# A change to a kernel

A Trainium2 kernel in Tile for eight cores. Each change is traced through the code before it is run; then its result is given, and at the end why.

## The inputs

From the reference program:

~~~python
D_MODEL = 1024
BATCH = 1
SEQ = 256
DEPTH = 1
CHUNK = 64
MEM_LEN = 256
CONV_DIM = D_MODEL
CONV_WIDTH = 3
SB_HEADS = 16
SB_HEAD_DIM = 64
SB_DIM = SB_HEADS * SB_HEAD_DIM
SB_BLOCK = 128
X_HEADS = 4
X_HEAD_DIM = 256
X_DIM = X_HEADS * X_HEAD_DIM
N_BRANCH = 3
D_FF = 4 * D_MODEL
EPS = 1e-6
IN_SPLITS = [CONV_DIM, CONV_DIM, CONV_DIM, SB_DIM, SB_DIM, SB_DIM, X_DIM, N_BRANCH * D_MODEL]
IN_COLS = int(sum(IN_SPLITS))
DEPTH_2 = 2
FOX_HEADS = 8
FOX_HEAD_DIM = 64
FOX_WIDTH = FOX_HEADS * FOX_HEAD_DIM
RET_HEADS = 4
RET_HEAD_DIM = 128
RET_WIDTH = RET_HEADS * RET_HEAD_DIM
MIX_WIDTH = FOX_WIDTH + RET_WIDTH
IN_COLS_2 = 3 * FOX_WIDTH + FOX_HEADS + 4 * RET_WIDTH
D_FF_2 = 4 * D_MODEL
Q_BLOCK = 128
RET_CHUNK = 128
ROPE_BASE = 10000.0
LN_EPS = 1e-5
GN_EPS = 1e-5
DEEPNORM_ALPHA = (2 * DEPTH_2) ** 0.25
DEEPNORM_BETA = (8 * DEPTH_2) ** -0.25
_drawn_inputs = setup_float32
def setup_float32(seed=0):
    out = dict(first_inputs(seed))
    for name, value in second_inputs(seed + 1).items():
        if name != "x":
            out[name + "_2"] = value
    return out
def setup_float32(seed=0):
    import zlib
    import numpy as np
    out = dict(_drawn_inputs(seed))
    spreads = {}
    factors = {'g_mix': 2.689,
     'g_mem': 8.0,
     'q_norm_g': 8.0,
     'k_norm_g': 8.0,
     'g_mlp': 3.034,
     'ret_gn_g_2': 8.0}
    for name, (base, spread) in spreads.items():
        noise = np.random.default_rng([zlib.crc32(name.encode()), seed]).standard_normal(out[name].shape)
        drawn = base * np.exp(spread * noise) if base else spread * noise
        out[name] = __import__('jax').numpy.asarray(drawn.astype(out[name].dtype))
    for name, factor in factors.items():
        out[name] = (out[name] * factor).astype(out[name].dtype)
    return out
def setup_inputs():
    return {k: jnp.asarray(v).astype(jnp.bfloat16) for k, v in setup_float32(0).items()}
~~~

## The kernel

This version passes the check below. Parts that the changes do not touch are left out, as marked.

~~~python
import numpy as np
from concourse import mybir
import concourse.bass as bass
A8 = ("core_a", "core_b", "hbm")
BF = mybir.dt.bfloat16
HF = mybir.dt.float16
F32 = mybir.dt.float32
ACT = mybir.ActivationFunctionType
OP = mybir.AluOpType
AX = mybir.AxisListType
ALPHA = (2 * 2) ** 0.25
def input_shard_spec():
    col = (None, None, A8)
    return {
        "w_conv_out": col, "w_sb_out": col, "w_x_out": col, "w_out": col,
        "w_up": col, "w_down": (None, A8, None),
        "w_out_2": col, "w_ff1_2": col, "w_ff2_2": (None, A8, None),
        "conv_w": col, "g_mlp": (None, A8), "b_forget_2": (None, A8),
        "ret_gn_g_2": (None, ("core_a", "core_b"), "hbm"),
    }
def _consts():
    i = np.arange(128)
# ... lines 23 to 56 left out
def kernel(tc, ins, outs):
# ... lines 58 to 60 left out
    G = [list(range(8))]
# ... lines 62 to 70 left out
    with es:
# ... lines 72 to 77 left out
        pm = es.enter_context(tc.tile_pool(name="pm", bufs=4, space=bass.MemoryType.PSUM))
        pa = es.enter_context(tc.tile_pool(name="pa", bufs=4, space=bass.MemoryType.PSUM))
        def W(name, shape, dt=BF, tag=None):
            return wp.tile(shape, dt, name=name, tag=tag or name)
        def T(name, shape, dt=F32, bufs=None, tag=None):
            if tag is None:
                if dt == F32 and list(shape) == [128, 256]:
                    tag, bufs = "f256", 8
                elif dt == F32 and shape[-1] in (384, 512) or list(shape) == [128, 2, 256] and dt == F32:
                    tag, bufs = "f512", 4
                elif shape[-1] <= 2:
                    bufs = bufs or 2
                else:
                    bufs = min(bufs or 2, 2)
            return tp.tile(shape, dt, name=name, tag=tag or name, **({"bufs": bufs} if bufs else {}))
        cnt = [0]
        def PM(shape, dt=F32):
            cnt[0] += 1
            return pm.tile(shape, dt, name="pm%d" % cnt[0], tag="mm")
        def PA(shape, dt=F32):
            cnt[0] += 1
            return pa.tile(shape, dt, name="pa%d" % cnt[0], tag="acc")
        def R(name, shape, dt=HF, tag=None):
            return ap_.tile(shape, dt, name=name, tag=tag or name)
        V, S, P, gp, sy = nc.vector, nc.scalar, nc.tensor, nc.gpsimd, nc.sync
        Uag = [R("uag%d" % i, [128, 8, 256]) for i in range(3)]
        Mag = R("mag", [128, 8, 256])
# ... lines 105 to 108 left out
        def halves(t):
            v = t[:].rearrange("p (h r) f -> p h (r f)", h=2)
            return [v[:, h, :].rearrange("p (b t) -> p b t", b=8) for h in range(2)]
        X1h, X2h, PAh = halves(X1ag), [halves(Uag[2]), halves(Uag[0])], halves(PAg)
        MXh = halves(Mag)
        HS = [slice(0, 128), slice(128, 256)]
        pid = sy.partition_id()
        hd = pid // 2
        odd = pid % 2
        vec1 = W("vec1", [64, 128])
        vec2 = W("vec2", [32, 128])
# ... lines 120 to 122 left out
        xt = T("xt", [128, 2, 1024], BF, bufs=4, tag="b4")
        xv = ins["x"][0].rearrange("(a p) n -> p a n", p=128)
        cbb = W("cbb", [128, 384])
        S.dma_start(out=xt[:, 0, :], in_=xv[:, 0, :])
        gp.dma_start(out=vec1[0:8, :], in_=ins["g_mix"][0].rearrange("(k p) -> k p", p=128))
        S.dma_start(out=cbb[:, 0:128], in_=cbb_d[:, 0:128])
        S.dma_start(out=xt[:, 1, :], in_=xv[:, 1, :])
        S.dma_start(out=cbb[:, 128:384], in_=cbb_d[:, 128:384])
        cb = W("cb", [128, 768], HF)
        gp.dma_start(out=cb[:], in_=ch_d[:, :])
        vecm = W("vecm", [8, 128])
        gp.dma_start(out=vecm[:], in_=ins["g_mem"][0].rearrange("(k p) -> k p", p=128))
        ident_b, foxneg, sbneg = cbb[:, 0:128], cbb[:, 128:256], cbb[:, 256:384]
        ident, ones_h, mask01, tri, nones, perm = [cb[:, i * 128:(i + 1) * 128] for i in range(6)]
        rows = {"g_mix": (0, 0), "g_mem": (2, 0)}
        nr = [8, 0]
        def vrow(name, ap, n, grp, w=128, eng=gp):
            vec = (vec1, vec2)[grp]
            eng.dma_start(out=vec[nr[grp]:nr[grp] + n, 0:w], in_=ap)
            rows[name] = (grp, nr[grp])
            nr[grp] += n
        vrow("qn", ins["q_norm_g"][0].rearrange("(k p) -> k p", p=128), 2, 0)
        vrow("kn", ins["k_norm_g"][0].rearrange("(k p) -> k p", p=128), 2, 0)
        vrow("conv_w", ins["conv_w"][0], 3, 0)
        vrow("g_mlp", ins["g_mlp"][:, :], 1, 0)
        gp.dma_start(out=sel[:], in_=sel_d[:, :])
        w_in = ins["w_in"][0]
        def wsl(name, src, c0, n, eng=sy):
            t = W(name, [128, 8, n], tag={"w_sq": "s2a", "w_sk": "s2b", "w_sv": "s3", "w_ch": "s2c"}.get(name))
            eng.dma_start(out=t[:], in_=src[:, bass.ds(c0, n)].rearrange("(k p) n -> p k n", p=128))
            return t
        w_sq = wsl("w_sq", w_in, 3072 + pid * 128, 128)
        w_sk = wsl("w_sk", w_in, 4096 + pid * 128, 128)
        mt = T("mt", [128, 2, 1024], BF, bufs=4, tag="b4")
        mv_ = ins["mem"][0].rearrange("(a p) n -> p a n", p=128)
        sy.dma_start(out=mt[:], in_=mv_)
        w_sv = wsl("w_sv", w_in, 5120 + pid * 128, 128)
        w_k = wsl("w_k", ins["w_mem_kv"][0], hd * 256, 256)
        w_xq = wsl("w_xq", w_in, 6144 + hd * 256, 256)
        w_v = wsl("w_v", ins["w_mem_kv"][0], 1024 + pid * 128, 128)
        w_ch = wsl("w_ch", w_in, pid * 128, 128)
        w_cc = wsl("w_cc", w_in, 2048 + pid * 128, 128)
        w_cb = wsl("w_cb", w_in, 1024 + pid * 128, 128)
        w_g = [wsl("w_g%d" % i, w_in, 7168 + 1024 * i + pid * 128, 128) for i in range(3)]
        xl = T("xl", [128, 2, 128], BF, bufs=1)
        sy.dma_start(out=xl[:], in_=ins["x"][0][:, bass.ds(pid * 128, 128)].rearrange("(a p) n -> p a n", p=128))
        def wout(name, src, tag=None):
            t = W(name, [128, 8, 128], tag=tag)
            sy.dma_start(out=t[:], in_=src.rearrange("(p j) n -> p j n", p=128))
            return t
        def gate(t):
            gp.memset(t[0:1, 0, 0:1], 0.0)
        def wup(name, src, tag):
            t = W(name, [128, 8, 512], tag=tag)
            gate(t)
            for h in range(2):
                sy.dma_start(out=t[:, :, h * 256:(h + 1) * 256], in_=src[:, h * 256:(h + 1) * 256].rearrange("(p j) n -> p j n", p=128))
            return t
        def wdown(name, src, tag):
            t = W(name, [128, 4, 1024], tag=tag)
            gate(t)
            for h in range(2):
                sy.dma_start(out=t[:, :, h * 512:(h + 1) * 512], in_=src[:, h * 512:(h + 1) * 512].rearrange("(k p) n -> p k n", p=128))
            return t
        w_yo = {}
        for i in (1, 2, 0):
            w_yo[i] = wout("w_yo%d" % i, ins[("w_conv_out", "w_sb_out", "w_x_out")[i]][0])
        w_o = W("w_o", [128, 8, 128])
        w_up = W("w_up", [128, 8, 512], tag="wup_a")
        def load_up(h, q):
            c, j = slice(h * 256, (h + 1) * 256), slice(q * 4, q * 4 + 4)
            gp.memset(w_up[0:1, q * 4, h * 256:h * 256 + 1], 0.0)
            sy.dma_start(out=w_up[:, j, c], in_=ins["w_up"][0][:, c].rearrange("(p j) n -> p j n", p=128)[:, j, :])
        gbr = W("gbr", [1, 256])
        bf = W("bf", [1, 2])
        gnr = W("gnr", [2, 128])
        raws = [W("gbraw%d" % i, [128, 2, 8]) for i in range(3)]
        def small_loads():
            for nm in ("ln1_g_2", "ln1_b_2", "ln2_g_2", "ln2_b_2"):
                vrow(nm, ins[nm][:, bass.ds(pid * 128, 128)], 2, 1, eng=sy)
            sy.dma_start(out=gbr[:, 0:128], in_=ins["ln2_g_2"][1:2, bass.ds(pid * 128, 128)])
            sy.dma_start(out=gbr[:, 128:256], in_=ins["ln2_b_2"][1:2, bass.ds(pid * 128, 128)])
            for l in range(2):
                sy.dma_start(out=bf[:, l:l + 1], in_=ins["b_forget_2"][l:l + 1, :])
            for h in range(2):
                sy.dma_start(out=gnr[:, h * 64:(h + 1) * 64], in_=ins["ret_gn_g_2"][:, :, :].rearrange("l a f -> l (a f)"))
            for raw, (gk, bk, l) in zip(raws, (("ln1_g_2", "ln1_b_2", 0), ("ln1_g_2", "ln1_b_2", 1), ("ln2_g_2", "ln2_b_2", 0))):
                sy.dma_start(out=raw[:, 0, :], in_=ins[gk][l].rearrange("(p j) -> p j", p=128))
                sy.dma_start(out=raw[:, 1, :], in_=ins[bk][l].rearrange("(p j) -> p j", p=128))
        small_loads()
        d2 = [{}, {}]
        def pj(t, l, c0, n):
            sy.dma_start(out=t, in_=ins["w_in_2"][l][:, bass.ds(c0, n)].rearrange("(p j) n -> p j n", p=128))
        def load_ret(l):
            d = d2[l]
            d["rk"] = W("rk%d" % l, [128, 8, 128], tag="s2c" if l else "w_cc")
            gate(d["rk"])
            pj(d["rk"][:], l, 2056 + hd * 128, 128)
        def load_rq(l):
            d = d2[l]
            d["rq"] = W("rq%d" % l, [128, 8, 128], tag="s2b" if l else "w_cb")
            gate(d["rq"])
            pj(d["rq"][:], l, 1544 + hd * 128, 128)
        def load_tok(l):
            d = d2[l]
            t = d["tok"] = W("tok%d" % l, [128, 8, 257], tag="s3" if l else "w_k")
            gate(t)
            pj(t[:, :, 0:64], l, 1024 + pid * 64, 64)
            pj(t[:, :, 64:128], l, 2568 + hd * 128 + (1 - odd) * 64, 64)
            pj(t[:, :, 128:192], l, 2568 + hd * 128 + odd * 64, 64)
            pj(t[:, :, 192:256], l, 3080 + pid * 64, 64)
            pj(t[:, :, 256:257], l, 1536 + pid, 1)
        def load_fqk(l):
            d = d2[l]
            d["fqk"] = W("fqk%d" % l, [128, 8, 128], tag="s2a" if l else "w_g0")
            gate(d["fqk"])
            pj(d["fqk"][:, :, 0:64], l, pid * 64, 64)
            pj(d["fqk"][:, :, 64:128], l, 512 + pid * 64, 64)
        def load_mlp(l):
            d = d2[l]
            t = d["o"] = W("wo2_%d" % l, [128, 8, 128], tag="w_g2" if l else "w_g1")
            gate(t)
            sy.dma_start(out=t[:], in_=ins["w_out_2"][l].rearrange("(p j) n -> p j n", p=128))
            d["f1"] = wup("wf1_%d" % l, ins["w_ff1_2"][l], "wup_a" if l else "wup_b")
            d["f2"] = wdown("wf2_%d" % l, ins["w_ff2_2"][l], "wdn_a" if l else "wdn_b")
        onesb = W("onesb", [128, 1])
        V.memset(onesb[:], 1.0)
        eps5 = W("eps5", [128, 1], F32)
        V.memset(eps5[:], 1e-5)
        zero = W("zero", [128, 1], F32)
        V.memset(zero[:], 0.0)
        one = W("one", [128, 1], F32)
        V.memset(one[:], 1.0)
        ecst = W("ecst", [128, 2], F32)
        V.memset(ecst[:], float(np.float32(np.e)))
        mhalf = W("mhalf", [128, 2], F32)
        V.memset(mhalf[:], -0.5)
        one11 = W("one11", [1, 128])
        V.memset(one11[:], 1.0)
        warm = T("warm", [128, 1], F32, bufs=1)
        S.activation(warm[:], one[:], ACT.Exp, bias=zero[:], scale=1.0)
        mean1 = W("mean1", [128, 1])
        V.memset(mean1[:], 1.0 / 1024)
        zt = W("zt", [128, 2, 33], HF)
        z2 = W("z2", [128, 2, 97], HF)
        fqA = W("fqA", [97, 256], HF)
        e0 = W("e0", [33, 128], HF)
        fkA = W("fkA", [97, 256], HF)
        def act(o, i, f, bias=None, scale=1.0, **kw):
            S.activation(o, i, f, bias=bias if bias is not None else zero[0:i.shape[0], :], scale=scale, **kw)
        def copyS(o, i, scale=1.0):
            S.activation(o, i, ACT.Copy, scale=scale)
        def mm(o, l, r, start, stop):
            P.matmul(o, l, r, start=start, stop=stop, skip_group_check=True)
        def preload():
            w_ = T("pre", [128, 1], F32, bufs=1)
            act(w_[:], one[:], ACT.Exp)
        vt1 = W("vt1", [128, 64], F32)
        vt2 = W("vt2", [128, 32], F32)
        vt3 = W("vt3", [128, 8], F32)
        def vcol(name, k=0):
            g, c = rows[name]
            return (vt1, vt2, vt3)[g][:, c + k:c + k + 1]
# ... lines 286 to 298 left out
        semi = [0]
        def bcast(sends, acq, after=None):
            s = cc.sems[semi[0]]
            semi[0] += 1
            tot = 0
            for o, i, pat in sends:
                tot += cc.remote_dma_broadcast_einops(o, i, remote_sem=s, **pat)
            if after:
                after()
            cc.wait_inc(s, tot, acquire=[a for a in acq])
        AGP = dict(repeat="R (a b) f -> S (R a) b f", sizes={"b": 8})
        def ag(dst, src, after=None):
            bcast([(dst, src, AGP)], [dst], after)
        def keep_warm(n):
            ps = PM([128, 256])
            for _ in range(n):
                mm(ps[:], ident, cb[:, 0:256], True, True)
        def diag_bc(col2):
            ps = PM([128, 256])
            for a in range(2):
                dg = T("dg", [128, 128], HF, bufs=4, tag="dg")
                V.tensor_scalar(dg[:], ident, col2[:, a:a + 1], None, OP.mult)
                mm(ps[:, a * 128:(a + 1) * 128], ones_h, dg[:], True, True)
            return ps
        def proj(w, x, n0=0, n=128, po=0, ps=None, stop=True):
            ps = PM([128, 256]) if ps is None else ps
            for k in range(8):
                mm(ps[po:po + n, 0:256] if len(ps.shape) == 2 else ps, w[:, k, n0:n0 + n], x[:, k, :], k == 0, stop and k == 7)
            return ps
# ... lines 328 to 377 left out
        def sb_z(ps, hp, first, last):
            mm(ps[:, 0:256], kT[hp, 0:128], qT[hp, :], first, last)
            mm(ps[:, 256:384], kT[hp, 128:256], qT[hp, 128:256], False, last)
# ... lines 381 to 443 left out
        def softplus(h):
            sp = T("sp", [128, 384], HF, bufs=2)
            V.scalar_tensor_tensor(sp[:], zs[h][:], 0.0, azs[h][:], OP.max, OP.add)
            for b in (0, 256):
                V.tensor_tensor(sp[:, b:b + 128], sp[:, b:b + 128], mask01, OP.mult)
            sps.append(sp)
# ... lines 450 to 486 left out
        aT = []
        for h in range(2):
            hp = slice(h * 64, h * 64 + 64)
            sp = sps[h]
            c = PM([128, 384])
            sb_z(c, hp, True, False)
            mm(c[:, 0:128], ident_b, sbneg, False, False)
            mm(c[:, 256:384], ident_b, sbneg, False, False)
            mm(c[:, 0:256], tri, sp[:, 0:256], False, False)
            mm(c[:, 128:256], nones, sp[:, 256:384], False, True)
            mm(c[:, 256:384], tri, sp[:, 256:384], False, True)
            at = T("at", [128, 384], HF, bufs=2)
            act(at[:], c[:], ACT.Exp)
            aT.append(at)
        for a in range(2):
            V.reciprocal(sms[a][:], sms[a][:])
            V.tensor_scalar(pbs[a][:], pbs[a][:], sms[a][:], None, OP.mult)
        u = T("u", [128, 258], F32, bufs=1)
        V.memset(u[:, 0:2], 0.0)
        V.tensor_tensor(u[:, 2:258], cc_ps[:], ch[:], OP.mult)
        pT = R("pT", [128, 2, 256])
        pt_ps = PM([128, 2, 256], HF)
        for a in range(2):
            for m in range(2):
                P.transpose(pt_ps[:, m, a * 128:(a + 1) * 128], pbs[a][:, m * 128:(m + 1) * 128], ident)
        copyS(pT[:], pt_ps[:])
        o_ps = PM([128, 256])
        for h in range(2):
            hp = slice(h * 64, h * 64 + 64)
            mm(o_ps[hp, :], vS[:, 0, hp], aT[h][:, 0:256], True, False)
            mm(o_ps[hp, 128:256], vS[:, 1, hp], aT[h][:, 256:384], False, True)
        oS = R("oS", [128, 256])
        V.tensor_copy(oS[:], o_ps[:])
        ag(Uag[1][:], oS[:])
        cb_ps = proj(w_cb, xg)
        y = T("y", [128, 256], F32, bufs=1)
        V.tensor_scalar(y[:], u[:, 2:258], vcol("conv_w", 2), None, OP.mult)
        V.scalar_tensor_tensor(y[:], u[:, 1:257], vcol("conv_w", 1), y[:], OP.mult, OP.add)
        V.scalar_tensor_tensor(y[:], u[:, 0:256], vcol("conv_w", 0), y[:], OP.mult, OP.add)
        V.tensor_tensor(y[:], y[:], r_bc[:], OP.mult)
        ox_ps = PM([128, 256])
        for m in range(2):
            mm(ox_ps[:], vX[:, m, :], pT[:, m, :], m == 0, m == 1)
        oX = R("oX", [128, 256])
        copyS(oX[:], ox_ps[:])
        ag(Uag[2][:], oX[:])
        uC = R("uC", [128, 256])
        V.tensor_tensor(uC[:], cb_ps[:], y[:], OP.mult)
        hold = {"w_up": w_up}
        def up1():
            gate(w_o)
            sy.dma_start(out=w_o[:], in_=ins["w_out"][0].rearrange("(p j) n -> p j n", p=128))
            load_up(0, 0)
        def up2():
            load_up(0, 1)
            load_up(1, 0)
        def up3():
            load_up(1, 1)
        ag(Uag[0][:], uC[:], up1)
        gt = R("gt", [128, 3, 256], F32)
        for i in range(3):
            ps = proj(w_g[i], xg)
            V.tensor_tensor(gt[:, i, :], ps[:], r_bc[:], OP.mult)
            act(gt[:, i, :], gt[:, i, :], ACT.Tanh, scale=0.5)
        xl_ps = PM([128, 256], BF)
        for a in range(2):
            P.transpose(xl_ps[:, a * 128:(a + 1) * 128], xl[:, a, :], ident_b)
        x0 = R("x0", [128, 256], F32)
        copyS(x0[:], xl_ps[:])
        x0g = R("x0g", [128, 256], F32)
        S.activation(x0g[:], x0[:], ACT.Copy, scale=vcol("g_mlp"))
        gh = W("gh", [128, 1], F32)
        V.tensor_scalar(gh[:], vcol("g_mlp"), 0.5, None, OP.mult)
        def late_consts():
            crt = W("crt", [128, 512], HF)
            gate3(crt)
            sy.dma_start(out=crt[:], in_=cr_d[:, :])
            cf = W("cf", [128, 256], F32)
            gate3(cf)
            sy.dma_start(out=cf[:], in_=cf_d[:, :])
            late["crt"], late["cf"] = crt, cf
        def late_dec():
            dec = W("dec", [128, 384], F32)
            gate3(dec)
            sy.dma_start(out=dec[:], in_=dec_d[bass.ds(hd, 1), :, :].rearrange("a p n -> p (a n)"))
            late["dec"] = dec
        def gate3(t):
            gp.memset(t[0:1, 0:1], 0.0)
        mg_acc = T("mga", [128, 256], F32, bufs=2)
        mrg = R("mrg", [128, 256])
        for n, i in enumerate((1, 2)):
            ps = PM([128, 256])
            for j in range(8):
                mm(ps[:], w_yo[i][:, j, :], Uag[i][:, j, :], j == 0, j == 7)
            if n == 0:
                V.scalar_tensor_tensor(mg_acc[:], gt[:, i, :], 1.0, ps[:], OP.add, OP.mult)
            else:
                m1 = T("m1", [128, 256], F32, bufs=2)
                V.scalar_tensor_tensor(m1[:], gt[:, i, :], 1.0, ps[:], OP.add, OP.mult)
                V.tensor_tensor(mg_acc[:], mg_acc[:], m1[:], OP.add)
        w_dn = W("w_dn", [128, 4, 1024], tag="wdn_a")
        hold["w_dn"] = w_dn
        def load_dn(h):
            gp.memset(w_dn[0:1, 0, h * 512:h * 512 + 1], 0.0)
            sy.dma_start(out=w_dn[:, :, h * 512:(h + 1) * 512], in_=ins["w_down"][0][:, h * 512:(h + 1) * 512].rearrange("(k p) n -> p k n", p=128))
        for h in range(2):
            ps = PM([128, 128])
            for j in range(8):
                mm(ps[:], w_yo[0][:, j, :], Uag[0][:, j, HS[h]], j == 0, j == 7)
            m1 = T("m1h", [128, 128], F32, bufs=2)
            V.scalar_tensor_tensor(m1[:], gt[:, 0, HS[h]], 1.0, ps[:], OP.add, OP.mult)
            V.tensor_tensor(mrg[:, HS[h]], mg_acc[:, HS[h]], m1[:], OP.add)
            bcast([(MXh[h], mrg[:, HS[h]], AGP)], [MXh[h]], up2 if h else None)
        keep_warm(9)
        sidx = [0]
        def xsend(src, dst, after=None):
            bcast([(dst, src, AGP)], [dst], after)
        def stats_x(xf, h, ln):
            xs = T("xs", [128, 2, 128], BF, bufs=2)
            act(xs[:, 1, :], xf[:, HS[h]], ACT.Square)
            if ln:
                V.tensor_copy(xs[:, 0, :], xf[:, HS[h]])
            else:
                gp.memset(xs[:, 0, :], 0.0)
            return xs
        def stats_out(xs, h, sg, after=None):
            st_ps = PM([1, 256])
            mm(st_ps[:], mean1[:], xs[:].rearrange("p a f -> p (a f)"), True, True)
            st = T("st", [1, 256], F32, bufs=2)
            copyS(st[:], st_ps[:])
            bcast([(sg[h][0:16, :], st[:], dict(repeat="R p (q f) -> S (R q p) f", sizes={"q": 2}))], [sg[h][0:16, :]], after)
        def stats_new():
            sidx[0] += 1
            return Sag[sidx[0] - 1]
        def stats_send(xf, ln, after=None):
            sg = stats_new()
            xss = [stats_x(xf, h, ln) for h in range(2)]
            for h in range(2):
                stats_out(xss[h], h, sg, after if h else None)
            return sg
        def ln_new():
            return {k: T(k, [128, 2], F32) for k in ("tnm", "tvar", "trs")}
        def ln_a(st, sg, h, mean=True):
            m_ps = PM([128, 2])
            P.matmul(m_ps[:], sg[h][:], sel[:, 0:2], start=True, stop=True)
            c = slice(h, h + 1)
            if not mean:
                V.tensor_copy(st["tvar"][:, c], m_ps[:, 1:2])
            else:
                V.tensor_scalar(st["tnm"][:, c], m_ps[:, 0:1], -1.0, None, OP.mult)
                V.tensor_tensor(st["tvar"][:, c], st["tnm"][:, c], st["tnm"][:, c], OP.mult)
                V.tensor_tensor(st["tvar"][:, c], m_ps[:, 1:2], st["tvar"][:, c], OP.subtract)
            gp.tensor_tensor(st["trs"][:, c], st["tvar"][:, c], mhalf[:, 0:1], OP.pow)
        def ln_b(st, h, ms):
            c = slice(h, h + 1)
            V.tensor_copy(zt[:, h, 0:1], st["tnm"][:, c])
            V.tensor_tensor(zt[:, h, 32:33], st["tvar"][:, c], st["trs"][:, c], OP.mult)
            z_ps = PM([33, 128], HF)
            P.transpose(z_ps[:], zt[:, h, :], ident)
            V.tensor_copy(ms[:, HS[h]], z_ps[:])
        def diag_rstd(st, h):
            dg = T("dg", [128, 128], HF, bufs=4, tag="dg")
            V.tensor_scalar(dg[:], ident, st["trs"][:, h:h + 1], None, OP.mult)
            return dg
        def bc_rstd(st, h, rstd, dg=None):
            dg = dg or diag_rstd(st, h)
            r_ps = PM([128, 128])
            mm(r_ps[:], ones_h, dg[:], True, True)
            copyS(rstd[:, HS[h]], r_ps[:])
        def bc_nmu(ms, before=None):
            u_ps = PM([128, 256])
            mm(u_ps[:], e0[:], ms[:], True, True)
            nmu = T("nmu", [128, 256], F32)
            if before:
                before()
            copyS(nmu[:], u_ps[:])
            return nmu
        def colsum(z, w, n, name):
            ps = PM([33, n])
            for j in range(8):
                mm(ps[:], z[:, j, :], w[:, j, 0:n], j == 0, j == 7)
            t = T(name, [33, n], HF, bufs=1)
            copyS(t[:], ps[:])
            return t
        def colsum_a(z, w, cw):
            ps = PM([128, 2])
            for j in range(8):
                mm(ps[:], w[:, j, 0:128], z[:, j, 0:33:32], j == 0, j == 7)
            copyS(cw[:, 0:33:32], ps[:])
        def colsum_b(cw, name):
            ps = PM([33, 128], HF)
            P.transpose(ps[:], cw[:], ident)
            t = T(name, [33, 128], HF, bufs=1)
            copyS(t[:], ps[:])
            return t
        def mlp(xh, w1, w2_, cs, sg, wait_fn, consume, after=None, mid=None, early=None):
            hid = T("hid", [128, 2, 4, 128], BF, bufs=1)
            ups = [PA([128, 4, 128]) for _ in range(2)]
            st = ln_new()
            ms = T("ms", [33, 256], HF, bufs=2)
            rstd = T("rstd", [128, 256], F32)
            def up(h, ms_):
                for m in ms_:
                    for j in range(8):
                        mm(ups[h][:, m, :], w1[:, j, m * 128:(m + 1) * 128], xh[h][:, j, :], j == 0 and m == 0, j == 7 and cs is None)
            def corr(h):
                if cs is not None:
                    for m in range(4):
                        mm(ups[h][:, m, :], cs[:, m * 128:(m + 1) * 128], ms[:, HS[h]], False, True)
            def lnb(h):
                bc_rstd(st, h, rstd)
                if cs is not None:
                    ln_b(st, h, ms)
            def evac(h):
                for q in range(2):
                    rl = T("rl", [128, 2, 128], F32, tag="f256", bufs=8)
                    V.scalar_tensor_tensor(rl[:], ups[h][:, 2 * q:2 * q + 2, :], 0.0,
                                           rstd[:, HS[h]].unsqueeze(1).to_broadcast([128, 2, 128]), OP.max, OP.mult)
                    act(hid[:, h, 2 * q:2 * q + 2, :], rl[:], ACT.Square)
            up(0, range(2))
            ln_a(st, sg, 0, cs is not None)
            if cs is None:
                up(1, range(1))
                ln_a(st, sg, 1, False)
                up(1, range(1, 2))
                up(0, range(2, 4))
                lnb(0)
                lnb(1)
            else:
                up(0, range(2, 3))
                ln_a(st, sg, 1, cs is not None)
                up(0, range(3, 4))
                up(1, range(1))
                lnb(0)
                up(1, range(1, 2))
                lnb(1)
            corr(0)
            evac(0)
            up(1, range(2, 4))
            if early:
                early(rstd, ms)
            corr(1)
            evac(1)
            part = T("part", [128, 2, 8, 128], BF, bufs=4, tag="b4")
            for h in range(2):
                accs = [(PA, PM)[i // 2]([128, 2, 128]) for i in range(4)]
                for kk in range(2):
                    for n in range(8):
                        for k in (2 * kk, 2 * kk + 1):
                            mm(accs[n // 2][:, n % 2, :], w2_[:, k, n * 128:(n + 1) * 128], hid[:, h, k, :], k == 0 and n % 2 == 0, k == 3)
                        if kk and n % 2:
                            o, i = part[:, h, n - 1:n + 1, :], accs[n // 2][:]
                            if n in (1, 5):
                                V.tensor_copy(o, i)
                            else:
                                copyS(o, i)
                bcast([(PAh[h], part[:, h], dict(rearrange="R p S f -> S p R f"))], [PAh[h]], after if h else None)
            wait_fn(rstd)
            consume(0)
            if mid:
                mid()
            consume(1)
        def reduce_parts(h):
            ps = PM([128, 128])
            for r in range(8):
                mm(ps[:], ident_b, PAh[h][:, r, :], r == 0, r == 7)
            return ps
        def w_out_half(w, mx, h):
            ps = PM([128, 128])
            for j in range(8):
                mm(ps[:], w[:, j, :], mx[h][:, j, :], j == 0, j == 7)
            return ps
        xgs = T("xgs", [128, 256], HF)
        x1 = R("x1", [128, 256], F32)
        for h in range(2):
            ps = w_out_half(w_o, MXh, h)
            V.scalar_tensor_tensor(xgs[:, HS[h]], ps[:], gh[:], x0g[:, HS[h]], OP.mult, OP.add)
            xsend(xgs[:, HS[h]], X1h[h], up3 if h else None)
            V.scalar_tensor_tensor(x1[:, HS[h]], ps[:], 0.5, x0[:, HS[h]], OP.mult, OP.add)
        late = {}
        def l0a():
            load_dn(0)
            load_dn(1)
            load_tok(0)
        keep_warm(4)
        sg = stats_send(x1[:], False, l0a)
        keep_warm(1)
        bfb = W("bfb", [128, 2], F32)
        gnt = W("gnt", [128, 2], F32)
        gbt = [W("gb1_0", [128, 8, 33]), W("gb1_1", [128, 8, 33]), W("gb2_0", [128, 8, 33])]
        GB = {}
        def setup_late():
            v_ps = PM([128, 32], BF)
            P.transpose(v_ps[:], vec2[:], ident_b[0:32, 0:32])
            V.tensor_copy(vt2[:], v_ps[:])
            b_ps = PM([128, 2])
            mm(b_ps[:], one11[:], bf[:], True, True)
            V.tensor_copy(bfb[:], b_ps[:])
            gb_ps = PM([128, 256])
            mm(gb_ps[:], one11[:], gbr[:], True, True)
            GB["f"] = W("gbf", [128, 256], F32)
            V.tensor_copy(GB["f"][:], gb_ps[:])
            ga = W("ga", [128, 8], F32)
            c0 = rows["ln1_g_2"][1]
            V.tensor_scalar(ga[:], vt2[:, c0:c0 + 8], ALPHA, None, OP.mult)
            GB["a"] = ga
            gn_ps = PM([128, 2], BF)
            P.transpose(gn_ps[:], gnr[:], ident_b[0:2, 0:2])
            V.tensor_scalar(gnt[:], gn_ps[:], 0.5, None, OP.mult)
        def ga_col(nm, l):
            i = ("ln1_g_2", "ln1_b_2", "ln2_g_2", "ln2_b_2").index(nm)
            return GB["a"][:, 2 * i + l:2 * i + l + 1]
        def wait0(r1):
            keep_warm(7)
            w_ = T("lnw", [128, 1], F32, bufs=1)
            act(w_[:], one[:], ACT.Ln)
        x2b = R("x2b", [128, 256])
        x2 = R("x2", [128, 256], F32)
        def l0c():
            load_rq(0)
            late_consts()
            load_fqk(0)
            late_dec()
            load_mlp(0)
        def consume0(h):
            ps = reduce_parts(h)
            V.tensor_tensor(x2b[:, HS[h]], ps[:], x1[:, HS[h]], OP.add)
            xsend(x2b[:, HS[h]], X2h[0][h], l0c if h else None)
            V.tensor_tensor(x2[:, HS[h]], ps[:], x1[:, HS[h]], OP.add)
        mlp(X1h, hold["w_up"], hold["w_dn"], None, sg, wait0, consume0, after=lambda: load_ret(0))
        keep_warm(4)
        setup_late()
        for z, raw in zip(gbt, raws):
            gp.memset(z[:], 0.0)
            gp.tensor_scalar(z[:, :, 0], raw[:, 0, :], 1.0, None, OP.mult)
            gp.tensor_scalar(z[:, :, 32], raw[:, 1, :], 1.0, None, OP.mult)
        cws = {}
        for nm in ("rk", "rq", "fqk"):
            cws[nm] = W("cw_" + nm, [128, 33], HF)
            gp.memset(cws[nm][:], 0.0)
        crt, cf, dec = late["crt"], late["cf"], late["dec"]
        cosT, sinT = crt[:, 0:256], crt[:, 256:512]
        triu, ones_f = cf[:, 0:128], cf[:, 128:256]
        aY = R("aY", [128, 256], F32)
        aYg = R("aYg", [128, 256], F32)
        sgn = None
        css = {}
        for l in range(2):
            d = d2[l]
            norm = l == 1
            xh = X2h[l]
            tk_ps = [PA([128, 257]) for _ in range(2)]
            kq_ps = PM([128, 2, 256])
            fqk_ps = PM([128, 256])
            rstd = None
            geps = T("geps", [128, 2], F32)
            def p_tok(a, c0=0, c1=257, first=True, js=range(8)):
                for j in js:
                    mm(tk_ps[a][:, c0:c1], xh[a][:, j, :], d["tok"][:, j, c0:c1], j == 0 and first, j == 7 and not norm)
            def p_kq(i, a):
                for j in range(8):
                    mm(kq_ps[:, i, HS[a]], d[("rq", "rk")[i]][:, j, :], xh[a][:, j, :], j == 0 and i == 1 and a == 0, j == 7 and not norm)
            def p_fqk(a):
                for j in range(8):
                    mm(fqk_ps[:, HS[a]], d["fqk"][:, j, :], xh[a][:, j, :], j == 0 and a == 0, j == 7 and not norm)
            def c_tok(c0, c1):
                for a in range(2):
                    mm(tk_ps[a][:, c0:c1], ms[:, HS[a]], css["tok"][:, c0:c1], False, True)
            fl = T("fl", [128, 2], F32)
            fa = T("fa", [128, 2], F32)
            qk = T("rqk", [128, 2, 256], HF, bufs=1)
            tv = T("tv", [128, 2, 256], HF, bufs=1)
            rgt = tv[:, :, 192:256]
            t1 = T("t1", [128, 2, 256], HF, bufs=1)
            t2 = T("t2", [128, 2, 256], HF, bufs=1)
            qkr = T("qkr", [128, 2, 256], HF, bufs=1)
            cs_t = T("ct", [128, 2], F32)
            def forget():
                for a in range(2):
                    V.scalar_tensor_tensor(fl[:, a:a + 1], tk_ps[a][:, 256:257], rtk[:, a:a + 1] if norm else 1.0, bfb[:, l:l + 1], OP.mult, OP.add)
                V.scalar_tensor_tensor(fa[:], fl[:], -1.0, fl[:], OP.mult, OP.min)
                gp.tensor_tensor(fa[:], ecst[:], fa[:], OP.pow)
                V.tensor_scalar(fl[:], fl[:], -1.0, 0.0, OP.mult, OP.max)
            def rotate():
                rot_ps = PM([128, 2, 256])
                mm(rot_ps[:].rearrange("p a f -> p (a f)"), perm, qk[:].rearrange("p a f -> p (a f)"), True, True)
                for i in (1, 0):
                    gp.tensor_tensor(t1[:, i, :], qk[:, i, :], cosT, OP.mult)
                for i in (1, 0):
                    V.tensor_tensor(t2[:, i, :], rot_ps[:, i, :], sinT, OP.mult)
            def cumf():
                c_ps = PM([128, 2])
                P.matmul(c_ps[:, 0:1], triu, fl[:, 0:1], start=True, stop=True, skip_group_check=True)
                P.matmul(c_ps[:, 1:2], ones_f, fl[:, 0:1], start=True, stop=False, skip_group_check=True)
                P.matmul(c_ps[:, 1:2], triu, fl[:, 1:2], start=False, stop=True, skip_group_check=True)
                V.tensor_scalar(cs_t[:], c_ps[:], 1.0 / 16, None, OP.mult)
                V.tensor_copy(z2[:, :, 64], cs_t[:])
                V.tensor_tensor(z2[:, :, 96], cs_t[:], z2[:, :, 64], OP.subtract)
            def cumT():
                z_ps = PA([97, 256], HF)
                for a in range(2):
                    P.transpose(z_ps[:, a * 128:(a + 1) * 128], z2[:, a, :], ident)
                copyS(fkA[64:97, :], z_ps[64:97, :])
            sgt = T("sgt", [128, 2, 64], F32, bufs=1)
            def silu():
                act(sgt[:], rgt, ACT.Tanh, scale=0.5)
                gp.tensor_scalar(sgt[:], sgt[:], 1.0, None, OP.add)
                gp.tensor_tensor(sgt[:], sgt[:], rgt, OP.mult)
            if norm:
                stats_out(xs2[0], 0, sgn)
                p_tok(0, js=range(5))
                stats_out(xs2[1], 1, sgn, lambda: load_mlp(1))
                p_tok(0, js=range(5, 8))
                p_kq(1, 0)
# ... lines 901 to 924 left out
                forget()
                for i, nm in ((1, "rk"), (0, "rq")):
                    mm(kq_ps[:, i, :], css[nm][:], ms[:], False, True)
                copyS(qk[:], kq_ps[:])
                V.tensor_scalar(geps[:], lst["tvar"][:], 1e-5, None, OP.mult)
# ... lines 930 to 933 left out
                def softplus():
                    act(fa[:], fa[:], ACT.Ln, bias=one[:])
                    preload()
# ... lines 937 to 940 left out
                gp.tensor_tensor(aY[:], aY[:], rstd[:], OP.mult)
                gp.tensor_scalar(aY[:], aY[:], ga_col("ln2_g_2", 0), ga_col("ln2_b_2", 0), OP.mult, OP.add)
                V.scalar_tensor_tensor(fqA[0:64, :], fqk_ps[0:64, :], 0.125, rstd[0:64, :], OP.mult, OP.mult)
                p_tok(1, 0, 256, False, js=range(4))
# ... lines 945 to 991 left out
            def fmax(a):
                nb = T("fnb", [128, 1], F32, bufs=2)
                V.tensor_reduce(nb[:], fss[a][:, 0:(a + 1) * 128], AX.X, OP.max, negate=True)
                p = T("fp", [128, 256], HF, bufs=2)
                sm = T("fsm", [128, 1], F32, bufs=2)
                act(p[:, 0:(a + 1) * 128], fss[a][:, 0:(a + 1) * 128], ACT.Exp, bias=nb[:], accum_out=sm[:])
                sms[a], fps[a] = sm, p
            def frec(a):
                V.reciprocal(sms[a][:], sms[a][:])
            def fscale(a):
                n = (a + 1) * 128
                V.tensor_scalar(fps[a][:, 0:n], fps[a][:, 0:n], sms[a][:], None, OP.mult)
# ... lines 1004 to 1014 left out
            def cs_part(js):
                for j in js:
                    mm(cs_ps[:], gbt[l][:, j, :], d["f1"][:, j, :], j == 0, j == 7)
            if norm:
                cs_part(range(5))
            else:
                keep_warm(6)
            bst = T("gbst", [128, 2, 6], F32, bufs=1)
            gmv = T("gmv", [128, 2, 2], F32, bufs=1)
# ... lines 1024 to 1040 left out
            gp.tensor_scalar(aYg[:], aY[:], vcol("ln1_g_2", l), None, OP.mult)
# ... lines 1042 to 1062 left out
            for h in range(2):
                bcast([(MXh[h][64:128], mix[64:128, HS[h]], AGP), (MXh[h][0:64], mix[0:64, HS[h]], AGP)], [MXh[h]])
            cs_part(range(5, 8) if norm else range(8))
            cs1 = T("cs1", [33, 512], HF, bufs=1)
            copyS(cs1[:], cs_ps[:])
            if norm:
                keep_warm(4)
            xgs = T("xgs", [128, 256], HF)
            xr = R("xr1_%d" % l, [128, 256], F32, tag="xr1")
            for h in range(2):
                ps = w_out_half(d["o"], MXh, h)
                V.scalar_tensor_tensor(xgs[:, HS[h]], ps[:], vcol("ln1_g_2", l), aYg[:, HS[h]], OP.mult, OP.add)
                xsend(xgs[:, HS[h]], X1h[h])
                V.tensor_tensor(xr[:, HS[h]], ps[:], aY[:, HS[h]], OP.add)
            keep_warm(4)
            sg = stats_send(xr[:], True, (lambda: (load_tok(1), load_ret(1), load_rq(1), load_fqk(1))) if l == 0 else None)
            keep_warm(2)
            def mid():
                if l == 0:
                    css["tok"] = colsum(gbt[2], d2[1]["tok"], 257, "cstok")
                    colsum_a(gbt[2], d2[1]["rk"], cws["rk"])
            y1 = T("y1", [128, 256], F32)
            y1g = T("y1g", [128, 256], F32)
            y1h = T("y1h", [128, 256], HF, bufs=1)
            def early(rstd, ms):
                nmu = bc_nmu(ms)
                gp.tensor_tensor(y1[:], xr[:], nmu[:], OP.add)
                gp.tensor_tensor(y1[:], y1[:], rstd[:], OP.mult)
                gp.tensor_scalar((y1 if l == 0 else y1h)[:], y1[:], ga_col("ln1_g_2", l), ga_col("ln1_b_2", l), OP.mult, OP.add)
            def wait1(rstd):
                if l == 0:
                    S.activation(y1g[:], y1[:], ACT.Copy, scale=vcol("ln2_g_2", l))
                    w_ = T("lnw", [128, 1], F32, bufs=1)
                    act(w_[:], one[:], ACT.Ln)
            if l == 0:
# ... lines 1098 to 1100 left out
                xs2 = []
                def consume(h):
                    ps = reduce_parts(h)
                    V.scalar_tensor_tensor(xgs2[:, HS[h]], ps[:], vcol("ln2_g_2", 0), y1g[:, HS[h]], OP.mult, OP.add)
                    xsend(xgs2[:, HS[h]], X2h[1][h])
                    V.tensor_tensor(xr2[:, HS[h]], ps[:], y1[:, HS[h]], OP.add)
                    xs2.append(stats_x(xr2, h, True))
            else:
# ... lines 1109 to 1113 left out
                def f_var(h):
                    V.bn_aggr(fmv[:, h, :], Bag[h][:].rearrange("p r s -> p (r s)"))
                    V.tensor_scalar(frs[:, h:h + 1], fmv[:, h, 1:2], 1e-5, None, OP.add)
                    gp.tensor_tensor(frs[:, h:h + 1], frs[:, h:h + 1], mhalf[:, 0:1], OP.pow)
                def f_q(h):
                    V.scalar_tensor_tensor(yq[:, h, :], xT[h][:], fmv[:, h, 0:1], GB["f"][:, 0:128], OP.subtract, OP.mult)
                def f_y(h):
                    V.scalar_tensor_tensor(yt[:, h, :], yq[:, h, :], frs[:, h:h + 1], GB["f"][:, 128:256], OP.mult, OP.add)
                    bcast([(PAh[h], yt[:, h, :], dict(repeat="R t f -> S t R f"))], [PAh[h]])
                fst = T("fst", [128, 2, 6], F32, bufs=1)
                def consume(h):
                    ps = PM([128, 128])
                    for r in range(8):
                        mm(ps[:], PAh[h][:, r, :], ident_b, r == 0, False)
                    mm(ps[:], y1h[:, HS[h]], ident, False, True)
                    if h:
                        f_var(0)
                        f_q(0)
                    V.bn_stats(fst[:, h, :], ps[:])
                    bcast([(Bag[h][:], fst[:, h, :], dict(repeat="R p s -> S p R s"))], [Bag[h][:]])
                    xT.append(ps)
            mlp(X1h, d["f1"], d["f2"], cs1, sg, wait1, consume, mid=mid, early=early)
            if l == 0:
                pass
            else:
# ... lines 1139 to 1143 left out
                for h in range(2):
                    (sy, S)[h].dma_start(out=ov[h], in_=PAh[h].rearrange("p r f -> p (r f)"))
~~~

## The check

Each version is built for the chip and then run in the instruction-level simulator with its race detector on. The run must end, and the outputs must be finite and agree with the reference within bounds. A version can fail by a data race, a semaphore race, a deadlock, NaN or inf, wrong values, a read of memory that it has not written, or a refusal by the build. The simulator fills memory that was never written with NaN and refuses most reads of bytes that still belong to an earlier tile. Tile gives a tile its slot at its first write; tiles of one tag take their slots in the order in which the code first writes them, while other ready work may be reordered; a deadlock over slots is found when the kernel is built. The race detector takes semaphore waits and drains, with what follows from them, as order. Queue order serves between TensorE's matmuls and transposes, except in the row-tile case below; on another engine it does not order a compute instruction's write after an earlier compute instruction's read, whatever the distance. It also counts as data races, when nothing orders them, two engines on one PSUM bank and 32-partition quadrant, reads included; two matmuls from different row tiles of one tiling mode into one bank and quadrant; and two Pool instructions in which different Q7 cores both read or both write the same 16 partitions, the cores being counted from each operand's start partition. A wait on an engine's compute instruction covers its earlier compute instructions. Most reads of SBUF or PSUM bytes last written under another tensor's name are refused, padding included.

## Change 1, to the kernel above

~~~diff
--- before.py
+++ after.py
@@ -199,17 +199,16 @@
         raws = [W("gbraw%d" % i, [128, 2, 8]) for i in range(3)]
         def small_loads():
             for nm in ("ln1_g_2", "ln1_b_2", "ln2_g_2", "ln2_b_2"):
-                vrow(nm, ins[nm][:, bass.ds(pid * 128, 128)], 2, 1, eng=sy)
-            sy.dma_start(out=gbr[:, 0:128], in_=ins["ln2_g_2"][1:2, bass.ds(pid * 128, 128)])
-            sy.dma_start(out=gbr[:, 128:256], in_=ins["ln2_b_2"][1:2, bass.ds(pid * 128, 128)])
+                vrow(nm, ins[nm][:, bass.ds(pid * 128, 128)], 2, 1, eng=S)
+            S.dma_start(out=gbr[:, 0:128], in_=ins["ln2_g_2"][1:2, bass.ds(pid * 128, 128)])
+            S.dma_start(out=gbr[:, 128:256], in_=ins["ln2_b_2"][1:2, bass.ds(pid * 128, 128)])
             for l in range(2):
-                sy.dma_start(out=bf[:, l:l + 1], in_=ins["b_forget_2"][l:l + 1, :])
+                S.dma_start(out=bf[:, l:l + 1], in_=ins["b_forget_2"][l:l + 1, :])
             for h in range(2):
-                sy.dma_start(out=gnr[:, h * 64:(h + 1) * 64], in_=ins["ret_gn_g_2"][:, :, :].rearrange("l a f -> l (a f)"))
+                S.dma_start(out=gnr[:, h * 64:(h + 1) * 64], in_=ins["ret_gn_g_2"][:, :, :].rearrange("l a f -> l (a f)"))
             for raw, (gk, bk, l) in zip(raws, (("ln1_g_2", "ln1_b_2", 0), ("ln1_g_2", "ln1_b_2", 1), ("ln2_g_2", "ln2_b_2", 0))):
-                sy.dma_start(out=raw[:, 0, :], in_=ins[gk][l].rearrange("(p j) -> p j", p=128))
-                sy.dma_start(out=raw[:, 1, :], in_=ins[bk][l].rearrange("(p j) -> p j", p=128))
-        small_loads()
+                S.dma_start(out=raw[:, 0, :], in_=ins[gk][l].rearrange("(p j) -> p j", p=128))
+                S.dma_start(out=raw[:, 1, :], in_=ins[bk][l].rearrange("(p j) -> p j", p=128))
         d2 = [{}, {}]
         def pj(t, l, c0, n):
             sy.dma_start(out=t, in_=ins["w_in_2"][l][:, bass.ds(c0, n)].rearrange("(p j) n -> p j n", p=128))
@@ -555,6 +554,7 @@
         copyS(x0[:], xl_ps[:])
         x0g = R("x0g", [128, 256], F32)
         S.activation(x0g[:], x0[:], ACT.Copy, scale=vcol("g_mlp"))
+        small_loads()
         gh = W("gh", [128, 1], F32)
         V.tensor_scalar(gh[:], vcol("g_mlp"), 0.5, None, OP.mult)
         def late_consts():
@@ -679,7 +679,7 @@
             t = T(name, [33, 128], HF, bufs=1)
             copyS(t[:], ps[:])
             return t
-        def mlp(xh, w1, w2_, cs, sg, wait_fn, consume, after=None, mid=None, early=None):
+        def mlp(xh, w1, w2_, cs, sg, wait_fn, consume, after0=None, mid=None, early=None):
             hid = T("hid", [128, 2, 4, 128], BF, bufs=1)
             ups = [PA([128, 4, 128]) for _ in range(2)]
             st = ln_new()
@@ -740,7 +740,7 @@
                                 V.tensor_copy(o, i)
                             else:
                                 copyS(o, i)
-                bcast([(PAh[h], part[:, h], dict(rearrange="R p S f -> S p R f"))], [PAh[h]], after if h else None)
+                bcast([(PAh[h], part[:, h], dict(rearrange="R p S f -> S p R f"))], [PAh[h]], None if h else after0)
             wait_fn(rstd)
             consume(0)
             if mid:
@@ -813,13 +813,14 @@
             V.tensor_tensor(x2b[:, HS[h]], ps[:], x1[:, HS[h]], OP.add)
             xsend(x2b[:, HS[h]], X2h[0][h], l0c if h else None)
             V.tensor_tensor(x2[:, HS[h]], ps[:], x1[:, HS[h]], OP.add)
-        mlp(X1h, hold["w_up"], hold["w_dn"], None, sg, wait0, consume0, after=lambda: load_ret(0))
+        mlp(X1h, hold["w_up"], hold["w_dn"], None, sg, wait0, consume0, after0=lambda: load_ret(0))
         keep_warm(4)
         setup_late()
         for z, raw in zip(gbt, raws):
             gp.memset(z[:], 0.0)
             gp.tensor_scalar(z[:, :, 0], raw[:, 0, :], 1.0, None, OP.mult)
             gp.tensor_scalar(z[:, :, 32], raw[:, 1, :], 1.0, None, OP.mult)
+        keep_warm(3)
         cws = {}
         for nm in ("rk", "rq", "fqk"):
             cws[nm] = W("cw_" + nm, [128, 33], HF)
~~~

### Trace

1. The hunks, in order.
 - `small_loads`: the engine of every DMA in it goes from `sy` to `S`. The targets are `vec2`, `gbr`, `bf`, `gnr` and `raws`. The early call `small_loads()` is removed.
 - The call is put back after `S.activation(x0g[:], ...)`, ahead of `gh`.
 - `mlp`: keyword `after` becomes `after0`.
 - The partial-sum `bcast` in `mlp` passes `None if h else after0`, so the callback runs at h = 0.
 - The layer-0 call passes `after0=lambda: load_ret(0)`, which touches tag `w_cc`.
 - `keep_warm(3)` is added after the `gbt` loop. It takes one `mm` slot of pool `pm`.

2. Legality of the DMAs on `S`. The ten small loads become 4 into `vec2`, 2 into `gbr`, 2 into `bf`, 2 into `gnr` and 6 into `raws`, which corrects ten to sixteen. All are plain copies with BF at the destination, and their sources feed BF tiles through `sy` in the old version. The Trainium skill's DMA page gives SP and ACT the same plain HWDGE form, and a cast would be refused on both. Neither side is PSUM. The dtype question therefore does not depend on which of the two queues is used.

3. Descriptor count: `raw[:, 0, :]` is 128 partitions with 8 contiguous elements each, so 128 runs spread over 16 engines. This is far below 65,535 per engine. `gnr` is 2 rows of 64.

4. The dynamic offset. `pid = sy.partition_id()` is made on `sy`, and six moved loads use `bass.ds(pid * 128, 128)` on `S`: four `vrow` calls and two for `gbr`. Is the value usable on another engine? Every printed use before the change is issued by `sy`: `wsl`, `xl`, `pj`, `late_dec`, `vrow(..., eng=sy)` and the two `gbr` loads.
 - Against it: `vrow` defaults to `gp`, and exactly the pid-dependent calls name `sy`.
 - For it: `wsl` carries an `eng=sy` parameter although every one of its calls has a `pid` or `hd` offset, so the helper is written for another engine as well. Offsets are also written as expressions (`pid * 128`, `hd * 256`), and expressions are lowered to register operations.
 - No printed line shows a refusal and none shows a cross-engine use. `pid` is not a hand-kept register that is later rewritten, so staleness does not arise. The question remains open and is the main risk.

5. Who writes before whom.
 - `vec2` is read whole by `P.transpose(v_ps[:], vec2[:], ident_b[0:32, 0:32])` in `setup_late`. The four `vrow` calls fill rows 0-1, 2-3, 4-5 and 6-7. Rows 8-31 need another writer, and lines 120 to 122 are left out. The row set is the same in both versions, so the move changes only when rows 0-7 land.
 - A fill in those lines precedes the DMAs in program order in both versions, so the tracker orders the DMA after it.
 - `gbr`, `bf` and `gnr` are first read in `setup_late`, and `raws` in the `gbt` loop. All of these reads are traced after the new call site, which stands before `late_consts`. Tile makes each a read after write with a semaphore.

6. Python-time state. `rows["ln1_g_2"]` and its siblings are set by `vrow`. Does anything look them up before the new site? `x0g` uses `vcol("g_mlp")`, and the conv lines use `conv_w`; both are in group 0 and are set early. `vcol("ln1_g_2", l)` occurs in the layer loop, and `rows["ln1_g_2"][1]` in `setup_late`. Both come later. `nr[1]` starts at 0 and is used only by these four calls among the printed lines, so `c0` stays 0.
 Lines 286 to 298 and 328 to 377 are left out. By the statement of the excerpt they are untouched, and group 1 could not be transposed there, since `setup_late` fills `vt2`.

7. Slots. `vec2`, `gbr`, `bf`, `gnr` and `gbraw0..2` each have their own tag through `tag or name`. A later first write therefore displaces no other tile of the same tag. Could a new slot cycle form? For data, the S DMAs wait only for a `vec2` fill, if one exists. They sit behind `x0g` on the ACT queue, and `x0g` waits for `x0` and the `g_mlp` column, neither of which needs the small loads. No cycle appears.

8. ACT neighbours. Before the site stands `S.activation(x0g...)`; afterwards come the `xs` square and the later copies. The DMAs write none of the tiles that these read. A DMA issued from ACT completes independently of the queue, so the readers need its full semaphore. Tile emits that wait, because the readers' dependency is on the DMA itself.

9. `after0`. At h = 0 the order is: send `part[:, 0]`, then `load_ret(0)`, then `cc.wait_inc` for `PAh[0]`. Formerly this stood between the send and the wait at h = 1. `load_ret(0)` does `gate(d["rk"])`, a `gp.memset` into tag `w_cc`, then the DMA on `sy`. Does the slot still have a reader?
 The first owner `w_cc` feeds `cc_ps`, which is consumed by `V.tensor_tensor(u[:, 2:258], cc_ps[:], ch[:], OP.mult)`. That stands long before the layer-0 MLP and before the `Uag[1]` gather. Those matmuls need nothing from the `PAh` exchange, so the memset waits only for completed or independent work.

10. Does an earlier `load_ret(0)` disturb other first writes in the tag? `w_cc` is first written by its load, then `rk0` is the next owner; `rk1` uses `s2c`. The order within the tag is unchanged. On the `sy` queue `load_ret(0)` still follows `l0a` and precedes `l0c`, which is called in `consume0(1)`. The weights of `l0c` have other tags.

11. Remote semaphores. `bcast` takes `cc.sems[semi[0]]` and advances before it calls `after`. `load_ret` makes no `bcast`, so the numbering is unchanged: h = 0 gets s, h = 1 gets s+1, on all eight cores alike. `tot` and `acquire` are untouched. The counts that the peers wait for do not depend on `rk0`.

12. Keyword use. The layer-0 call passes `after0=`. The loop's call passes only `mid=mid, early=early`, so `after0` is `None` and `if after:` skips it. No printed caller keeps `after=` for `mlp`.

13. `keep_warm(3)`. One `PM([128, 256])` is 1 KiB per partition, within a bank. Three matmuls go to it with start and stop both True, and nothing reads it. It uses `ident` and `cb[:, 0:256]`, which stay live because later code still uses `ident`. In the fourfold `mm` rotation it takes the slot of an earlier tile. The last four before it are `v_ps`, `b_ps`, `gb_ps` and `gn_ps` of `setup_late`, and their readers are the VectorE instructions traced right there. `v_ps` is freed by `V.tensor_copy(vt2[:], v_ps[:])`, which waits for no later PM tile. The next owner, `kq_ps`, shifts by one slot and follows a tile that is already evacuated. Each live tile has its own bank, and a slot passes on only after its tile's last reader, so a PE write meets no other engine's read there.

14. Arithmetic. All sources, destinations and operand orders are preserved, so the values stay the same. `gbt` still gets zeros, then columns 0 and 32 from `raws`.

15. Weighing. Ordering, slots, semaphores and values close. The riskiest new access is `S.dma_start(out=gbr[:, 0:128], in_=...bass.ds(pid * 128, 128))`, since its offset was formed on `sy`. If that is not accepted on ACT, the build refuses the kernel before anything runs. What favours acceptance is the `eng` parameter of `wsl` and the expression form of the offsets; nothing printed shows a refusal. A pass is forecast with limited confidence, with a refusal by the build as the alternative.

Verdict before the run: it passes the check (chance of passing: 57 in 100).

### Result

The version was refused by the build.

~~~text
AssertionError: Invalid engine Activation for AP AP(tensor=DRamTensorHandle(name='ln1_g_2', shape=VecI64([2, 1024]), dtype=dt.bfloat16, base_partition=0, manual_sbuf_range=None, manual_base_name=None, donated_from=None), offset=RuntimeValue(val=BinaryOp(left=RuntimeValue(val=RegisterHandle(name="SP_tmp_partition_id_125", engine=SP), min_val=0, max_val=7, guaranteed_mod_val=0, out_of_modulus=1), right=RuntimeValue(val=128, min_val=128, max_val=128, guaranteed_mod_val=0, out_of_modulus=128), op=mult), min_val=0, max_val=896, guaranteed_mod_val=0, out_of_modulus=128), ap=[[1024, 2], [1, 128]], const_val=None, runtime_checks=(), dep_tracking_offset=None)
~~~

## Trying a fix

Step 4 found this risk. The message's `ln1_g_2`, engine Activation and `SP_tmp_partition_id_125` with factor 128 are the first moved `vrow`; both `gbr` loads share the slip. A repair that leaves these loads on `S` must supply an offset formed on `S`; an ACT-side id keeps all six loads moved.

~~~diff
--- before.py
+++ after.py
@@ -114,4 +114,5 @@
         HS = [slice(0, 128), slice(128, 256)]
         pid = sy.partition_id()
+        pid_s = S.partition_id()
         hd = pid // 2
         odd = pid % 2
@@ -200,7 +201,7 @@
         def small_loads():
             for nm in ("ln1_g_2", "ln1_b_2", "ln2_g_2", "ln2_b_2"):
-                vrow(nm, ins[nm][:, bass.ds(pid * 128, 128)], 2, 1, eng=S)
-            S.dma_start(out=gbr[:, 0:128], in_=ins["ln2_g_2"][1:2, bass.ds(pid * 128, 128)])
-            S.dma_start(out=gbr[:, 128:256], in_=ins["ln2_b_2"][1:2, bass.ds(pid * 128, 128)])
+                vrow(nm, ins[nm][:, bass.ds(pid_s * 128, 128)], 2, 1, eng=S)
+            S.dma_start(out=gbr[:, 0:128], in_=ins["ln2_g_2"][1:2, bass.ds(pid_s * 128, 128)])
+            S.dma_start(out=gbr[:, 128:256], in_=ins["ln2_b_2"][1:2, bass.ds(pid_s * 128, 128)])
             for l in range(2):
                 S.dma_start(out=bf[:, l:l + 1], in_=ins["b_forget_2"][l:l + 1, :])
~~~

All six dynamic offsets on `S` now come from a value made on `S`, and every other use of `pid` or `hd` printed stays on `sy`. Both ids name the same core, so the columns are unchanged. New risks are that `S.partition_id()` is not offered as it is on `sy`, one more live register on ACT, and a fault that the refusal hid. The ordering of the late loads and the slot of `rk0` look sound, so a pass is likely. Chance of passing: 84 in 100.

The patched version passed the check.

The run confirms that `S.partition_id()` gives offsets that ACT DMAs accept, and that the rest of the change meets the check; the patched version was not run on a chip. The patch cures the fault and gives up no part of the change: all sixteen small loads stay on `S` at the late site. Its price is a second core id, held for ACT. An offset formed on `S` is needed only because the loads are to stay there: issuing the six again from `sy` would clear this refusal too, but would take back part of the move.

## Why change 1 failed

The rule is from the message: an access pattern whose offset is held in a register of one engine may not be given to an instruction issued by another. `pid * 128` stays an expression over the register made on SP; it is not re-read on the issuing engine. Before the change `eng=sy` in the `vrow` calls and `sy.dma_start` for `gbr` kept all six on the engine that made `pid`.

On a chip. The build refuses this version, so no program exists and nothing reaches a chip.

The trace in hindsight. Step 4 found the right place but went wrong in weighing it. It took the expression form of the offsets and the `eng` parameter of `wsl` as signs that another engine could use them. Neither shows that: every printed call of `wsl` leaves `eng` at its default `sy`. The printed code leaned the other way: `pid` is made by `sy.partition_id()`, every printed DMA with `pid`, `hd` or `odd` in its offset is issued by `sy`, and `vrow`, whose default is `gp`, is overridden with `eng=sy` in exactly the pid-dependent calls. Step 4 named the last of these as evidence against, yet left the question open, and step 15 put a pass above the refusal it named.

Step 2's corrected count of sixteen is right, and so are step 4's six dynamic loads. The patched version bears out steps 5 to 14 as far as the check can: with the six offsets formed on `S`, the late call, `after0` and `keep_warm(3)` all pass.

To carry over. When a DMA is moved to another issuing engine, trace each dynamic offset back to the engine that produced its register, here `sy.partition_id()`, and, if that is not the new engine, form the value anew there; loads with static addresses move freely in this respect.
